# A change to a kernel

A Trainium2 kernel in raw Bass. Each change is traced through the code before it is run; then its result is given, and at the end why.

## The inputs

From the reference program:

~~~python
D_MODEL = 1024
BATCH = 1
SEQ = 512
DEPTH = 2
CHUNK = 64
N_EVEN = (DEPTH + 1) // 2
N_ODD = DEPTH // 2
LRU_WIDTH = 512
LRU_BLOCKS = 8
LRU_BLOCK = LRU_WIDTH // LRU_BLOCKS
LRU_CONV = 4
LRU_C = 8.0
SB_HEADS = 8
SB_HEAD_DIM = 64
SB_WIDTH = SB_HEADS * SB_HEAD_DIM
SB_QBLOCK = 128
EVEN_IN = 2 * LRU_WIDTH + 3 * SB_WIDTH
EVEN_MIX = LRU_WIDTH + SB_WIDTH
SW_HEADS = 16
SW_KV_HEADS = 4
SW_GROUPS = SW_HEADS // SW_KV_HEADS
SW_HEAD_DIM = 64
SW_WINDOW = 128
SW_WINDOW_CHUNKS = SW_WINDOW // CHUNK
ODD_IN = (SW_HEADS + 2 * SW_KV_HEADS) * SW_HEAD_DIM
ROPE_THETA = 10000.0
D_FF = 2816
FFN_CONV = 3
RMS_EPS = 1e-6
kernel_name = "hybrid_rglru_stickbreak_swa_convffn"
~~~

The reference program's inputs, by name, type and shape:

~~~text
x: float32 [1, 512, 1024]
positions: int32 [1, 512]
even_w_in: float32 [1, 1024, 2560]
even_conv_w: float32 [1, 4, 512]
even_conv_b: float32 [1, 512]
lru_w_a: float32 [1, 8, 64, 64]
lru_b_a: float32 [1, 8, 64]
lru_w_x: float32 [1, 8, 64, 64]
lru_b_x: float32 [1, 8, 64]
lru_lambda: float32 [1, 512]
even_w_out: float32 [1, 1024, 1024]
odd_w_qkv: float32 [1, 1024, 1536]
odd_sinks: float32 [1, 16]
odd_w_o: float32 [1, 1024, 1024]
ffn_w_up: float32 [2, 1024, 5632]
ffn_conv_w: float32 [2, 3, 5632]
ffn_conv_b: float32 [2, 5632]
ffn_w_down: float32 [2, 2816, 1024]
norm_mix_pre: float32 [2, 1024]
norm_mix_post: float32 [2, 1024]
norm_ffn_pre: float32 [2, 1024]
norm_ffn_post: float32 [2, 1024]
~~~

## The kernel

This version passes the check below. Parts that the changes do not touch are left out, as marked.

~~~python
from contextlib import ExitStack
import numpy as np
import concourse.bass as bass
from concourse import mybir
F32 = mybir.dt.float32
F32R = mybir.dt.float32r
BF16 = mybir.dt.bfloat16
I32 = mybir.dt.int32
ALU = mybir.AluOpType
ACT = mybir.ActivationFunctionType
AX = mybir.AxisListType
P = 128
T = 512
D = 1024
DT = D // P
# ... lines 16 to 18 left out
HD = 64
# ... lines 20 to 27 left out
SCALE = HD ** -0.5
MASKED = -1e30
RING = 3
UK = 8
# ... lines 32 to 68 left out
SHIFT = 320
# ... lines 70 to 77 left out
def pre_sums(p):
    return (DT - 1) * p
# ... lines 80 to 95 left out
def build(nc, io, out):
    es = ExitStack()
    def sem(name):
        return es.enter_context(nc.semaphore(name))
    base = (nc.sbuf_base + 31) // 32 * 32
    where = [base]
    def at(name, shape, dt, offset):
        return nc.alloc_sbuf_tensor_at(name, shape, dt, offset=offset)
# ... lines 104 to 110 left out
    def place(name, shape, dt):
        t = at(name, shape, dt, where[0])
        where[0] += size(shape, dt)
        return t
    w_raw, w_lo, w_hi = [], [], []
    for s in range(RING):
        w_lo.append(at(f"w_lo{s}", [P, UK, 2, P], F32R, where[0]))
        w_raw.append(place(f"w_raw{s}", [P, UK, 2, P], F32))
        w_hi.append(place(f"w_hi{s}", [P, UK, 2, P], F32R))
        where[0] += SLOT_PAD
    x = place("x", [P, DT, T], F32)
    m_at = where[0]
    m = at("m", [P, DT, T], F32, m_at)
    hx_hi = place("hx_hi", [P, DT, T], F32R)
    hx_lo_f32 = at("hx_lo_f32", [P, DT, T], F32, where[0])
    hx_lo = place("hx_lo", [P, DT, T], F32R)
# ... lines 127 to 145 left out
    sumsq = place("sumsq", [P, T], F32)
    tmp0 = where[0]
    ug = place("ug", [P, T], F32)
    tri_mask = at("tri_mask", [P, 2 * P], F32, where[0])
# ... lines 150 to 160 left out
    sq = [at(f"sq{b}", [P, T], F32, tmp0 + (0, 2, 3)[b] * T * 4) for b in range(3)]
    diag = at("diag", [P, TT, P], F32, tmp0 + T * 4)
    class big:
        at_ = big0
    def inbig(name, shape, dt):
        t = at(name, shape, dt, big.at_)
# ... lines 167 to 176 left out
    q_at = big.at_
    qT = inbig("qT", [P, LT, T], F32)
    K_AT = [big.at_, sumsq_at, tmp0 + 2 * T * 4, tmp0 + 3 * T * 4]
    kT = [inbig("kT0", [P, T], F32), sumsq] + [at(f"kT{2 + i}", [P, T], F32, tmp0 + (2 + i) * T * 4) for i in range(2)]
    sp, sp_lo, sp_hi, z_s = [], [], [], []
    for e in range(2):
        sp_lo.append(at(f"sp_lo{e}", [P, SPAN], F32R, big.at_))
        sp.append(inbig(f"sp{e}", [P, SPAN], F32))
        z_s.append(at(f"z_s{e}", [P, SPAN], F32, big.at_))
        sp_hi.append(inbig(f"sp_hi{e}", [P, SPAN], F32R))
    tail, tail_lo, tail_hi = [], [], []
    for h in range(SB_HEADS):
        p = h // 2
        here = q_at + p * T * 4 if h % 2 == 0 else K_AT[p]
        tail.append(at(f"tail{h}", [P, TAIL], F32, here))
        tail_lo.append(at(f"tail_lo{h}", [P, TAIL], F32R, here))
        tail_hi.append(at(f"tail_hi{h}", [P, TAIL], F32R, big0 + (h % 2) * LT * T * 4 + p * T * 4))
    warm = at("warm", [P, HALF], F32, big0)
    lru0 = big.at_
    xc = inbig("xc", [P, LT, T], F32)
    ya_hi = at("ya_hi", [P, LT, T], F32R, big.at_)
    lru_a = at("lru_a", [P, LT, T], F32, big.at_)
    lru_r = inbig("lru_r", [P, LT, T], F32)
    ya_lo = at("ya_lo", [P, LT, T], F32R, big.at_)
    lru_i = inbig("lru_i", [P, LT, T], F32)
    gr = at("gr", [P, LT, T], F32, big.at_)
    xc_sw = at("xc_sw", [P, LT, T], F32, big.at_)
    lru_th = inbig("lru_th", [P, LT, T], F32)
    pos_i = at("pos_i", [P, T], I32, big.at_)
    assert big.at_ + T * 4 <= nc.sbuf_usable_end
    gate_w = at("gate_w", [P, 2, LT, P], F32, tables_at)
    ang, turns, angc = (at(n, [P, T], F32, big0 + (24 + i) * T * 4) for i, n in enumerate(("ang", "turns", "angc")))
    for layer in range(2):
        x_at = big0 + (1 + layer) * DT * T * 4
        w_lo.append(at(f"w_lo_x{layer}", [P, UK, 2, P], F32R, x_at))
        w_raw.append(at(f"w_raw_x{layer}", [P, UK, 2, P], F32, x_at))
        w_hi.append(at(f"w_hi_x{layer}", [P, UK, 2, P], F32R, x_at + DT * T * 4))
    shifted = []
    for s in range(RING):
        a = base + s * (2 * UK * 2 * P * 4 + SLOT_PAD) + SHIFT
        shifted.append((at(f"w_lo_s{s}", [P, UK, 2, P], F32R, a), at(f"w_raw_s{s}", [P, UK, 2, P], F32, a),
                        at(f"w_hi_s{s}", [P, UK, 2, P], F32R, a + UK * 2 * P * 4)))
    for slots, t in ((w_lo, hx_lo), (w_raw, hx_lo_f32)):
        for u in (U_LAST_OUT, U_OUT_END):
            assert OWN_SLOT.index(u) == len(slots) - RING
            slots.append(t[:, :, HALF:T].rearrange("p k (b n) -> p k b n", b=2))
    big.at_ = big0
    y_hi = inbig("y_hi", [P, DT, T], F32R)
    y_lo = inbig("y_lo", [P, DT, T], F32R)
    mix0 = big.at_
    big.at_ = mix0
    qr = inbig("qr", [P, KV, NCH, 2, CHUNK], F32)
    kk = at("kk", [P, KV, T], F32, tmp0)
    assert tmp0 + KV * T * 4 <= big0
    v1 = inbig("v1", [P, TT, KV * HD], F32)
    v1s = inbig("v1s", [P, TT, KV * HD], F32)
    rp, rsw = [], []
    for i in range(2):
        if i:
            w_hi.append(at("w_hi_o", [P, UK, 2, P], F32R, big.at_))
        rp.append([inbig(f"rp{i}{b}", [P, T], F32) for b in range(2)])
        rsw.append([inbig(f"rsw{i}{b}", [P, T], F32) for b in range(2)])
    w_hi.append(at("w_hi_e", [P, UK, 2, P], F32R, q_at))
    for lo, raw, hi in shifted:
        w_lo.append(lo)
        w_raw.append(raw)
        w_hi.append(hi)
    prob = [inbig(f"prob{b}", [P, 8, P], F32) for b in range(2)]
    probT = [inbig(f"probT{b}", [P, 8, P], F32) for b in range(2)]
    m_tok = at("m_tok", [P, TT, D], F32, m_at)
    x_tok = at("x_tok", [P, TT, D], F32, m_at + TT * D * 4)
    last_gain = at("last_gain", [P, D], F32, tables_at)
    ps = es.enter_context(nc.psum_tensor("ps", [P, 8 * T], F32))
    def bank(b, n=1):
        return ps[:, T * b:T * (b + n)]
# ... lines 252 to 261 left out
    def tokens_of(h):
        return slice(HALF * h, HALF * h + HALF)
# ... lines 264 to 278 left out
        return bank((6, 3)[h] if u == U_LAST_OUT else group_banks(group_of(u)) + h)
    S_BANKS, T_BANK, O_BANK = 4, 6, 7
    def half_bank(n):
        return n if n < 4 else 6 + n % 2
    def gate_bank(g):
        return bank(g % 3)
    SB_OUT = 3
    def sb_set(h):
        return 3 * (h % 2)
    warm_ready = sem("warm_ready")
    const_in, vec_in, pos_in, gates_in, sink_in = (sem(n) for n in (
        "const_in", "vec_in", "pos_in", "gates_in", "sink_in"))
    x_loaded = [sem(f"x_loaded{i}") for i in range(DT)]
    first_in = [sem(f"first_in{n}") for n in range(8)]
    first_hi, first_lo, pregain_in = sem("first_hi"), sem("first_lo"), sem("pregain_in")
    w_loaded = [sem(f"w_loaded{s}") for s in range(RING + len(OWN_SLOT))]
    up_first = sem("up_first")
    w_hi_done, w_lo_done, unit_done, group_evac = (sem(n) for n in (
        "w_hi_done", "w_lo_done", "unit_done", "group_evac"))
    half_mm, half_evac = sem("half_mm"), sem("half_evac")
    consts_cast = sem("consts_cast")
    hx_hi_done, hx_ready, post_t, x_new, m_first = (sem(n) for n in (
        "hx_hi_done", "hx_ready", "post_t", "x_new", "m_first"))
    sq_done, sum_done, ms_mm, std_done, rcol_done, diag_done, bc_mm, rbc_done = (sem(n) for n in (
        "sq_done", "sum_done", "ms_mm", "std_done", "rcol_done", "diag_done", "bc_mm", "rbc_done"))
    psq_done, psum_done, pms_mm, pstd_done, prcol_done, pdiag_done, pbc_mm = (sem(n) for n in (
        "psq_done", "psum_done", "pms_mm", "pstd_done", "prcol_done", "pdiag_done", "pbc_mm"))
    ahalf_mm, ahalf_evac = sem("ahalf_mm"), sem("ahalf_evac")
    psq_last = sem("psq_last")
    setup_v, setup_a = sem("setup_v"), sem("setup_a")
    xc_swapped = sem("xc_swapped")
    xc_center, xc_tap, gate_mm, gate_act, lru_act, lru_dve = (sem(n) for n in (
        "xc_center", "xc_tap", "gate_mm", "gate_act", "lru_act", "lru_dve"))
    y_hi_done, y_ready = sem("y_hi_done"), sem("y_ready")
    ya_hi_done, ya_ready, yb_hi_done, yb_ready = (sem(n) for n in ("ya_hi_done", "ya_ready", "yb_hi_done", "yb_ready"))
    z_mm, abs_done, exp_done, ln_done, sp_done, sp_hi_done, sp_lo_done = (sem(n) for n in (
        "z_mm", "abs_done", "exp_done", "ln_done", "sp_done", "sp_hi_done", "sp_lo_done"))
    cum_mm, w_done, av_mm = (sem(n) for n in ("cum_mm", "w_done", "av_mm"))
    tail_sum, tail_done, tail_hi_done, tail_lo_done = (sem(n) for n in ("tail_sum", "tail_done", "tail_hi_done", "tail_lo_done"))
    scaled, center, tapped, gelu_done, prod_done, g_hi_done, g_ready = (sem(n) for n in (
        "scaled", "center", "tapped", "gelu_done", "prod_done", "g_hi_done", "g_ready"))
    rope_sw = [[sem(f"rope_swapped{i}{b}") for b in range(2)] for i in range(2)]
    rope_raw, rope_tables, rope_cos, rope_mul, rope_done, v_shift, v_raw = (sem(n) for n in (
        "rope_raw", "rope_tables", "rope_cos", "rope_mul", "rope_done", "v_shift", "v_raw"))
    k_copied, sinkm_done = sem("k_copied"), sem("sinkm_done")
    s_mm, smax_done, negm_done, p_done, ex_done, sw_step, pn_done, pt_mm, pt_copied, o_mm = (sem(n) for n in (
        "s_mm", "smax_done", "negm_done", "p_done", "ex_done", "sw_step", "pn_done", "pt_mm", "pt_copied", "o_mm"))
    last_gain_in, xtok_mm, xtok_copied, mtok_mm, mtok_sq, mtok_done = (sem(n) for n in (
        "last_gain_in", "xtok_mm", "xtok_copied", "mtok_mm", "mtok_sq", "mtok_done"))
    tok_sum, tok_std, tok_rms, out_done, stored = (sem(n) for n in ("tok_sum", "tok_std", "tok_rms", "out_done", "stored"))
# ... lines 329 to 338 left out
        return t[:, bass.ds(i, 1), :].rearrange("p a t -> p (a t)") if not isinstance(i, int) else t[:, i, :]
    def sw_kw(s, c):
        return HD if s % 2 == 0 and c == 0 else P
    def by_head(t):
        return t.rearrange("p (h c) -> p h c", h=2)
    def y_tokens(t, s):
        kv, hf = s // 2, s % 2
        return t[:, 2 * kv:2 * kv + 2, HALF * hf:HALF * hf + HALF].rearrange("p g (c t) -> p g c t", t=CHUNK)
    def values_out():
        return bank(O_BANK).rearrange("p (c g t) -> p g c t", c=4, g=2)
    def split_at(layer, u):
        return {0: u + 4, 1: None, 2: None}.get(u - U_UP[layer], u + 2)
    block = es.enter_context(nc.Block())
    def first_piece(n):
        return n % 2, slice(2 * (n // 2), 2 * (n // 2) + 2)
    def piece_signal(n, early, done):
        return done if n >= 6 else early
    def piece_wait(engine, n, early, done):
        if n >= 6:
            engine.wait_ge(done, n - 5)
        else:
            engine.wait_ge(early, n + 1)
    @block.sync
    def _(sp_):
        def slot_free(u, i=None, per=0):
            if i is not None:
                sp_.wait_ge(unit_done, i * per + (u - RING + 1))
            elif slot_before(u) >= 0:
                sp_.wait_ge(unit_done, slot_before(u) + 1)
        def load(u, src, dst=None):
            sp_.dma_start(w_raw[buffer(u)][:] if dst is None else dst, src).then_inc(w_loaded[slot(u)], 16)
        def cols(w, c0):
            return w[c0 // (2 * P)]
        def whole(s, k=UK):
            return w_raw[s][:, 0:k].rearrange("p k b n -> p k (b n)")
        def load_cols(u, w, c0):
            slot_free(u)
            load(u, cols(w, c0), whole(buffer(u)))
        w_in, w_qkv = io["even_w_in"], io["odd_w_qkv"]
        order = [1024, 1536, 2048, 0, 256, 1280, 1792, 2304, 512, 768]
        def load_x(i):
            sp_.dma_start(x[:, i, :], io["x_t"][P * i:P * i + P, :]).then_inc(x_loaded[i], 16)
        def load_piece(n):
            u, ks = first_piece(n)
            sp_.dma_start(w_raw[u][:, ks].rearrange("p k b n -> p k (b n)"),
                          cols(w_in, order[u])[:, ks]).then_inc(first_in[n], 16)
        for q in range(4):
            load_x(2 * q)
            if q:
                load_x(2 * q + 1)
            load_piece(2 * q)
            load_piece(2 * q + 1)
            if q == 0:
                load_x(1)
        sp_.dma_start(const[:], io["consts"][:, 0:2 * P + 2]).then_inc(const_in, 16)
        sp_.dma_start(tri_mask[:], io["consts"][:, 2 * P + 2:4 * P + 2]).then_inc(const_in, 16)
        sp_.dma_start(vec[:, 16:], io["vectors"][:, 16:]).then_inc(vec_in, 16)
        load_cols(2, w_in, order[2])
        sp_.dma_start(pos_i[:], io["positions"][0:1, :].broadcast_to([P, T])).then_inc(pos_in, 16)
        sp_.dma_start(sink_row[:], io["odd_sinks"][0:1, :].broadcast_to([P, 16])).then_inc(sink_in, 16)
        for g, name in enumerate(("lru_w_a", "lru_w_x")):
            wv = io[name][0].rearrange("(i a) c d -> a c i d", a=2)
            for a in range(2):
                r = HD * (a if g == 0 else 1 - a)
                sp_.dma_start(gate_w[r:r + HD, g, :, HD * a:HD * a + HD], wv[a]).then_inc(gates_in, 16)
        for u in range(3, N_IN):
            load_cols(u, w_in, order[u])
            if u == 8:
                sp_.wait_ge(xc_tap, 3 * LT)
                for a in range(2):
                    r = HD * (1 - a)
                    sp_.dma_start(xc_sw[r:r + HD], xc[HD * a:HD * a + HD]).then_inc(xc_swapped, 16)
        for layer in range(2):
            if layer == 1:
                def swap_halves(i):
                    for b in range(2):
                        sp_.wait_ge(rope_raw, 2 * i + b + 1)
                        for a in range(4):
                            c = a ^ 1
                            sp_.dma_start(rsw[i % 2][b][32 * a:32 * a + 32, :], rp[i % 2][b][32 * c:32 * c + 32, :]).then_inc(rope_sw[i % 2][b], 16)
# ... lines 419 to 424 left out
                sp_.wait_ge(rope_done, 4)
                for kv in range(KV):
                    a, b = kv % 2, 1 - kv % 2
                    sp_.dma_start(kk[HD * b:HD * b + HD, kv, :], kk[HD * a:HD * a + HD, kv, :]).then_inc(k_copied, 16)
                sp_.wait_ge(v_raw, 4)
                sp_.dma_start(v1s[0:64, 1:TT, :], v1[64:128, 0:TT - 1, :]).then_inc(v_shift, 16)
                sp_.dma_start(v1s[64:128, 1:TT, :], v1[0:64, 1:TT, :]).then_inc(v_shift, 16)
                for i in (2, 3, 4):
                    swap_halves(i)
                    load_cols(U_OUT[1] + i - 2, io["odd_w_o"], 256 * (i - 2))
                sp_.wait_ge(unit_done, U_QKV + N_QKV)
                load_cols(U_LAST_OUT, io["odd_w_o"], 768)
                sp_.wait_ge(rope_done, 12)
                sp_.dma_start(last_gain[:], io["norm_ffn_post"][1:2, :].broadcast_to([P, D])).then_inc(last_gain_in, 16)
            if layer == 0:
                for j in range(N_OUT):
                    if U_OUT[0] + j == U_OUT_END:
                        sp_.wait_ge(unit_done, N_IN)
                    load_cols(U_OUT[0] + j, io["even_w_out"], 256 * j)
            w_up = io["ffn_w_up"][layer]
# ... lines 445 to 447 left out
            if layer == 0:
                sp_.wait_ge(av_mm, PAIRS)
            else:
                sp_.wait_ge(o_mm, SW_STEPS)
            for j in range(4):
                load_up(U_UP[layer] + j, j)
            with sp_.Fori(0, 6) as i:
                for j in range(RING):
                    load_up(U_UP[layer] + 4 + j, i * RING + (4 + j), i)
            if layer == 1:
                w_down = io["ffn_w_down_1"]
                for half in range(2):
                    for c, (k0, k1) in enumerate(WIDE_K):
                        u = U_DOWN[1] + len(WIDE_K) * half + c
                        slot_free(u)
                        load(u, w_down[half, :, k0:k1], wide(w_raw[buffer(u)])[:, 0:k1 - k0])
                continue
            w_down = io["ffn_w_down_0"]
            def load_down(u, c, i, per=0):
                k0, k1 = DOWN_K[c]
                slot_free(u, i if per else None, per)
                column = bass.ds(i, 1) if per else slice(i, i + 1)
                load(u, w_down[column, :, k0:k1].rearrange("a p k n -> p (a k) n"), whole(buffer(u), k1 - k0))
            with sp_.Fori(0, 3) as i:
# ... lines 472 to 475 left out
        for t in range(TT):
            for h in range(2):
                half = slice(h * D // 2, (h + 1) * D // 2)
                sp_.wait_ge(out_done, 2 * t + h + 1)
                sp_.dma_start(out[0, P * t:P * t + P, half], m_tok[:, t, half]).then_inc(stored, 16)
        sp_.wait_ge(stored, 16 * 2 * TT)
    @block.gpsimd
    def _(pool):
        def pre_norm(p):
            for i in range(1, DT):
                pool.wait_ge(sq_done, DT * p + i + 1)
                if i == 1:
                    if p:
                        pool.wait_ge(pms_mm, 2 * p)
                    ins = pool.tensor_tensor(sumsq[:], sq[0][:], sq[1][:], ALU.add)
                else:
                    pool.wait_ge(sum_done, pre_sums(p) + i - 1)
                    ins = pool.tensor_tensor(sumsq[:], sumsq[:], sq[i % 2][:], ALU.add)
                ins.then_inc(sum_done, 1)
        def whole_sums(bi, n):
            for i in range(1, n):
                pool.wait_ge(psq_done, post_squares(bi) + i + 1)
                if i == 1:
                    pool.wait_ge(ms_mm, bi + 1)
                    ins = pool.tensor_tensor(sumsq[:], sq[0][:], sq[1][:], ALU.add)
                else:
                    pool.wait_ge(psum_done, post_sums(bi) + i - 1)
                    ins = pool.tensor_tensor(sumsq[:], sumsq[:], sq[i % 3][:], ALU.add)
                ins.then_inc(psum_done, 1)
        def half_sums(bi, h):
            for j in range(2):
                q = 2 + 3 * h + j
                pool.wait_ge(psq_done, post_squares(bi) + q + 1)
                for b in range(2):
                    pool.wait_ge(psum_done, post_sums(bi) + 1 + 6 * h + 2 * j + b)
                    pool.tensor_tensor(sumsq[:, tokens_of(h)], sumsq[:, tokens_of(h)], sq[q % 3][:, tokens_of(b)], ALU.add).then_inc(psum_done, 1)
        def last_sum(bi, h):
            q = last_square(bi, h)
            pool.wait_ge(psq_done, post_squares(bi) + q + 1)
            pool.wait_ge(psum_done, post_sums(bi) + (5 + 2 * h if bi == 1 else 5 + 6 * h))
            pool.tensor_tensor(sumsq[:, tokens_of(h)], sumsq[:, tokens_of(h)], sq[q % 3][:, 0:HALF], ALU.add).then_inc(psum_done, 1)
            if h == 0:
                pool.wait_ge(psq_last, 2 * bi + 1)
                pool.wait_ge(psum_done, post_sums(bi) + 6)
                pool.tensor_tensor(sumsq[:, 0:HALF], sumsq[:, 0:HALF], sq[q % 3][:, HALF:T], ALU.add).then_inc(psum_done, 1)
        pre_norm(0)
        whole_sums(0, 2)
        half_sums(0, 0)
        last_sum(0, 0)
        half_sums(0, 1)
        last_sum(0, 1)
        pre_norm(1)
        whole_sums(1, 6)
        last_sum(1, 0)
        last_sum(1, 1)
        pre_norm(2)
        whole_sums(2, 2)
        half_sums(2, 0)
        half_sums(2, 1)
        last_sum(2, 1)
        pre_norm(3)
    @block.scalar
    def _(act):
        def split_hi(u, k=UK, i=None, per=RING, cnt=0):
            s = slot(u)
            at_ = loaded_at(u)
            act.wait_ge(w_loaded[s], at_ if i is None else i * cnt + at_)
            act.activation(w_hi[buffer(u)][:, 0:k], w_raw[buffer(u)][:, 0:k], ACT.Copy).then_inc(w_hi_done, 1)
        def square(p, i, src):
            if i >= 2:
                act.wait_ge(sum_done, pre_sums(p) + max(1, i - 2))
            elif p:
                act.wait_ge(pms_mm, 2 * p)
            act.activation(sq[i % 2][:], src, ACT.Square).then_inc(sq_done, 1)
# ... lines 550 to 552 left out
        def post_square(bi, q, src):
# ... lines 554 to 561 left out
            if q in (last_square(bi, 0), last_square(bi, 1)):
                act.activation(sq[q % 3][:, 0:HALF], src[:, 0:HALF], ACT.Square).then_inc(psq_done, 1)
                act.activation(sq[q % 3][:, HALF:T], src[:, HALF:T], ACT.Square).then_inc(psq_last, 1)
                return
            act.activation(sq[q % 3][:], src, ACT.Square).then_inc(psq_done, 1)
        def post_root(bi, h):
            act.wait_ge(pms_mm, 2 * bi + h + 1)
            act.activation(std[:, 2 * h:2 * h + 2], bank(7)[:, 2 * h:2 * h + 2], ACT.Sqrt, scale=1.0 / D, bias=eps).then_inc(pstd_done, 1)
        eps = narrow[:, 9, 0:1]
        def first_split_hi(n):
            u, ks = first_piece(n)
            act.wait_ge(first_in[n], 16)
            act.activation(w_hi[u][:, ks], w_raw[u][:, ks], ACT.Copy).then_inc(piece_signal(n, first_hi, w_hi_done), 1)
        def first_hx_hi(i):
            act.wait_ge(x_loaded[i], 16)
            act.activation(hx_hi[:, i, :], x[:, i, :], ACT.Identity, scale=gain(0, 0, i)).then_inc(hx_hi_done, 1)
        act.dma_start(vec[:, 0:16], io["vectors"][:, 0:16]).then_inc(pregain_in, 16)
        act.preload_act_table_set("sqrt_and_others")
        act.wait_ge(pregain_in, 16)
        first_hx_hi(0)
        first_split_hi(0)
        first_split_hi(1)
        first_hx_hi(1)
        for i in range(2, DT):
            if i % 2 == 0:
                first_split_hi(i)
            first_hx_hi(i)
            if i % 2 == 0:
                first_split_hi(i + 1)
            square(0, i - 2, x[:, i - 2, :])
        for i in (DT - 2, DT - 1):
            square(0, i, x[:, i, :])
        split_hi(2)
        root(0)
        act.wait_ge(setup_v, 1)
        act.activation(narrow[:, 1, 0:LT], narrow[:, 0, 0:LT], ACT.Exp, scale=-1.0).then_inc(setup_a, 1)
        def sines():
            act.wait_ge(setup_v, 3)
            act.activation(sin_t[:], ang[:], ACT.Sin).then_inc(setup_a, 1)
            act.activation(cos_t[:], angc[:], ACT.Sin).then_inc(setup_a, 1)
        def z_of(h):
            return bank(sb_set(h), 3)[:, 0:SPAN]
# ... lines 604 to 717 left out
        def boundary(bi, which, layer, last, splits):
            def hi(h, i):
                act.wait_ge(x_new, 2 * DT * bi + DT * h + i + 1)
# ... lines 721 to 731 left out
            for i in range(DT):
# ... lines 733 to 740 left out
            for i in range(DT):
# ... lines 742 to 752 left out
        def ffn_up(layer, j, u, i=None):
# ... lines 754 to 756 left out
            if i is not None or j or layer:
                act.wait_ge(prod_done, f)
            act.activation(cg[:], ug[:], ACT.Identity, scale=col(ffn_vec(layer, 2, j)), bias=col(ffn_vec(layer, 3, j))).then_inc(center, 1)
            act.wait_ge(group_evac, evacuated(g) if i is None else i * RING + evacuated(g))
            if i is not None or j or layer:
# ... lines 762 to 764 left out
            if v is not None:
# ... lines 766 to 770 left out
        def token_squares(half, t):
# ... lines 772 to 777 left out
            act.activation(sq[t % 2][:], wide_bank(half, t), ACT.Square, accum_out=narrow[:, t, half:half + 1]).then_inc(mtok_sq, 1)
# ... lines 779 to 873 left out
    def _(dve):
        def split_lo(u, k=UK, i=None):
            s = buffer(u)
            dve.wait_ge(w_hi_done, u + 1 if i is None else i * RING + (u + 1))
            dve.tensor_tensor(w_lo[s][:, 0:k], w_raw[s][:, 0:k], w_hi[s][:, 0:k], ALU.subtract).then_inc(w_lo_done, 1)
        def split_lo_part(u, k0, k1):
            s = buffer(u)
            dve.wait_ge(w_hi_done, u + 1)
            ins = dve.tensor_tensor(w_lo[s][:, k0:k1], w_raw[s][:, k0:k1], w_hi[s][:, k0:k1], ALU.subtract)
            if k1 == UK:
                ins.then_inc(w_lo_done, 1)
        def split_columns(u):
            s = buffer(u)
            dve.wait_ge(w_hi_done, u + 1)
            for b, done in enumerate((up_first, w_lo_done)):
                dve.tensor_tensor(w_lo[s][:, :, b], w_raw[s][:, :, b], w_hi[s][:, :, b], ALU.subtract).then_inc(done, 1)
        def inverse_rms(p):
# ... lines 891 to 895 left out
            for t in range(TT):
                ins = dve.tensor_scalar(diag[:, t, :], ident, rcol[:, t:t + 1], None, ALU.mult)
            ins.then_inc(diag_done, 1)
        def post_inverse(bi, h):
# ... lines 900 to 902 left out
            for t in (2 * h, 2 * h + 1):
                ins = dve.tensor_scalar(diag[:, t, :], ident, rcol[:, t:t + 1], None, ALU.mult)
            ins.then_inc(pdiag_done, 1)
        def spread(p):
            dve.wait_ge(bc_mm, p + 1)
            dve.tensor_copy(rbc[:], bank(6 if p else 4)).then_inc(rbc_done, 1)
        dve.memset(narrow[:, 9, 0:1], EPS)
        dve.memset(warm[:], 1.0).then_inc(warm_ready, 1)
        def first_split_lo(n):
            u, ks = first_piece(n)
            piece_wait(dve, n, first_hi, w_hi_done)
            dve.tensor_tensor(w_lo[u][:, ks], w_raw[u][:, ks], w_hi[u][:, ks], ALU.subtract).then_inc(piece_signal(n, first_lo, w_lo_done), 1)
        def first_hx_lo(i):
            dve.wait_ge(hx_hi_done, i + 1)
            dve.scalar_tensor_tensor(out=hx_lo[:, i, :], in0=x[:, i, :], scalar=gain(0, 0, i), in1=hx_hi[:, i, :],
                                     op0=ALU.mult, op1=ALU.subtract).then_inc(hx_ready, 1)
        dve.wait_ge(pregain_in, 16)
        first_hx_lo(0)
        first_split_lo(0)
        first_split_lo(1)
        first_hx_lo(1)
        for i in range(2, DT):
            if i % 2 == 0:
                first_split_lo(i)
            first_hx_lo(i)
            if i % 2 == 0:
                first_split_lo(i + 1)
        dve.wait_ge(const_in, 32)
        dve.tensor_scalar(tri_r[:], tri, -1.0, None, ALU.mult)
        dve.tensor_scalar(ones_r[:], ones, -1.0, None, ALU.mult)
        dve.tensor_copy(ident_r[:], ident)
        dve.tensor_copy(mask_r[:], mask).then_inc(consts_cast, 1)
        dve.wait_ge(vec_in, 16)
        lam = vec[:, V_LAM:V_LAM + LT]
        dve.scalar_tensor_tensor(out=narrow[:, 0, 0:LT], in0=lam, scalar=-1.0, in1=lam, op0=ALU.mult, op1=ALU.max).then_inc(setup_v, 1)
        split_lo(2)
        inverse_rms(0)
        spread(0)
        chain = sem("setup_chain")
        made = [0]
        def step(ins):
            made[0] += 1
            ins.then_inc(chain, 1)
            dve.wait_ge(chain, made[0])
        def rotary_angles():
# ... lines 948 to 955 left out
            step(dve.tensor_scalar(turns[:], ang[:], float(1 / (2 * np.pi)), magic, ALU.mult, ALU.add))
            step(dve.tensor_scalar(turns[:], turns[:], -magic, None, ALU.add))
            for c in (c1, c2, c3):
                step(dve.scalar_tensor_tensor(out=ang[:], in0=turns[:], scalar=-c, in1=ang[:], op0=ALU.mult, op1=ALU.add))
            step(dve.tensor_scalar(turns[:], ang[:], float(np.pi / 2), -2 * float(np.pi), ALU.is_gt, ALU.mult))
            step(dve.scalar_tensor_tensor(out=angc[:], in0=ang[:], scalar=float(np.pi / 2), in1=turns[:], op0=ALU.add, op1=ALU.add))
            step(dve.tensor_scalar(ang[:], ang[:], pi, -pi, ALU.min, ALU.max))
            dve.tensor_scalar(angc[:], angc[:], pi, -pi, ALU.min, ALU.max).then_inc(setup_v, 1)
        def softplus_lambda():
            e, s, s2, q = (narrow[:, r, 0:LT] for r in (1, 2, 3, 4))
            dve.wait_ge(setup_a, 1)
            step(dve.tensor_scalar(s, e, 2.0, None, ALU.add))
# ... lines 968 to 971 left out
            for k in (15, 13, 11, 9, 7, 5, 3):
                step(dve.scalar_tensor_tensor(out=q, in0=q, scalar=1.0 / k, in1=s2, op0=ALU.add, op1=ALU.mult))
            step(dve.scalar_tensor_tensor(out=q, in0=q, scalar=1.0, in1=s, op0=ALU.add, op1=ALU.mult))
            step(dve.tensor_scalar(s, vec[:, V_LAM:V_LAM + LT], -1.0, 0.0, ALU.mult, ALU.max))
            step(dve.scalar_tensor_tensor(out=q, in0=q, scalar=2.0, in1=s, op0=ALU.mult, op1=ALU.add))
# ... lines 977 to 988 left out
        def sb_softplus(h):
            dve.wait_ge(ln_done, h + 1)
            t = sp[h % 2]
            dve.scalar_tensor_tensor(out=t[:], in0=z_of(h), scalar=0.0, in1=t[:], op0=ALU.max, op1=ALU.add).then_inc(sp_done, 1)
# ... lines 993 to 996 left out
        def sb_tail(h):
            t = sp[h % 2]
            dve.wait_ge(sp_done, h + 1)
            dve.tensor_tensor(tail[h][:, 0:2 * P], t[:, T + P:T + TAIL], t[:, 2 * P:T], ALU.add).then_inc(tail_sum, 1)
            dve.wait_ge(tail_sum, h + 1)
            dve.tensor_tensor(tail[h][:, 2 * P:TAIL], t[:, 2 * T + P:SPAN], tail[h][:, P:2 * P], ALU.add).then_inc(tail_done, 1)
# ... lines 1003 to 1020 left out
        def evac_v(n, c0):
            half_done(n)
            for t in (2 * (n % 2), 2 * (n % 2) + 1):
                ins = dve.tensor_scalar(v0[:, t, c0:c0 + 256], bank(half_bank(n))[:, 256 * (t % 2):256 * (t % 2) + 256], rcol[:, t:t + 1], None, ALU.mult)
            ins.then_inc(half_evac, 1)
# ... lines 1026 to 1030 left out
        def taps(t):
            dve.wait_ge(xc_center, t + 1)
            for s in range(1, 4):
                if s > 1:
                    dve.wait_ge(xc_tap, 3 * t + s - 1)
                dve.scalar_tensor_tensor(out=xc[:, t, s:], in0=(ug, uv)[t % 2][:, 0:T - s], scalar=col(V_CONV + 4 * (3 - s) + t),
                                         in1=xc[:, t, s:], op0=ALU.mult, op1=ALU.add).then_inc(xc_tap, 1)
# ... lines 1038 to 1060 left out
        for p in range(PAIRS):
# ... lines 1062 to 1089 left out
            if p == 2:
# ... lines 1091 to 1094 left out
                dve.scalar_tensor_tensor(out=lru_th[:], in0=xc[:], scalar=1.0, in1=lru_th[:], op0=ALU.add, op1=ALU.mult).then_inc(lru_dve, 1)
# ... lines 1096 to 1103 left out
                for t in range(LT):
                    dve.tensor_tensor_scan(out=xc[:, t, :], data0=lru_a[:, t, :], data1=lru_i[:, t, :], initial=0.0,
                                           op0=ALU.mult, op1=ALU.add).then_inc(lru_dve, 1)
# ... lines 1107 to 1121 left out
        def m_copy(bi, i, u):
            for b in range(2):
                dve.wait_ge(psq_done, post_squares(bi) + 2 * i + b + 1)
                ins = dve.tensor_copy(m[:, 2 * i + b, :], bank(group_banks(group_of(u)) + b))
            ins.then_inc(group_evac, 1)
        def last_half_a_sum(bi):
            q = last_square(bi, 0)
            for b, squared in enumerate((psq_done, psq_last)):
                dve.wait_ge(squared, 2 * bi + 1 if b else post_squares(bi) + q + 1)
                dve.wait_ge(psum_done, post_sums(bi) + 5 + b)
                dve.tensor_tensor(sumsq[:, 0:HALF], sumsq[:, 0:HALF], sq[q % 3][:, tokens_of(b)], ALU.add).then_inc(psum_done, 1)
# ... lines 1133 to 1138 left out
        def boundary(bi, post, pre, last, splits):
            def normed(h, i):
# ... lines 1141 to 1146 left out
                if i:
                    dve.wait_ge(x_new, 2 * DT * bi + DT * h + i)
                dve.scalar_tensor_tensor(out=bank(6 + h)[:, HALF:T], in0=m[:, i, tokens_of(h)], scalar=gain(*post, i),
                                         in1=bank(6 + h)[:, 0:HALF], op0=ALU.mult, op1=ALU.mult).then_inc(post_t, 1)
            def add(h, i):
                dve.wait_ge(post_t, 2 * DT * bi + DT * h + i + 1)
                dve.tensor_tensor(x[:, i, tokens_of(h)], x[:, i, tokens_of(h)], bank(6 + h)[:, HALF:T], ALU.add).then_inc(x_new, 1)
            def lo(h, i):
                dve.wait_ge(hx_hi_done, DT + 2 * DT * bi + DT * h + i + 1)
# ... lines 1156 to 1158 left out
            for h in range(2):
                dve.wait_ge(pbc_mm, 2 * bi + h + 1)
                for i in range(2):
                    normed(h, i)
                    add(h, i)
                for i in range(DT):
# ... lines 1165 to 1167 left out
                    if i + 2 < DT:
                        normed(h, i + 2)
                        add(h, i + 2)
# ... lines 1171 to 1182 left out
        def ffn_up(layer, j, u, i=None):
# ... lines 1184 to 1186 left out
            dve.wait_ge(unit_done, u + 1 if i is None else i * RING + (u + 1))
            if i is not None or j or layer:
# ... lines 1189 to 1191 left out
            for s in (1, 2):
                for b, (src, dst) in enumerate(((ug, cg), (uv, cv))):
# ... lines 1194 to 1197 left out
                    dve.scalar_tensor_tensor(out=dst[:, s:], in0=src[:, 0:T - s], scalar=col(ffn_vec(layer, 2 - s, j + FT * b)),
                                             in1=dst[:, s:], op0=ALU.mult, op1=ALU.add).then_inc(tapped, 1)
            v = split_at(layer, u)
            if i is None and j == 3:
                split_columns(v)
            elif v is not None:
# ... lines 1204 to 1209 left out
        def token_gains(half, t):
# ... lines 1211 to 1213 left out
            if half == 1:
                dve.tensor_tensor(narrow[:, t, 4:5], narrow[:, t, 0:1], narrow[:, t, 1:2], ALU.add).then_inc(tok_sum, 1)
            cols = slice(T * half, T * half + T)
            dve.tensor_tensor(m_tok[:, t, cols], wide_bank(half, t), last_gain[:, cols], ALU.mult).then_inc(mtok_done, 1)
# ... lines 1218 to 1223 left out
            dve.wait_ge(xtok_copied, DT)
            for h in range(2):
                part = slice(h * D // 2, (h + 1) * D // 2)
                dve.scalar_tensor_tensor(out=m_tok[:, t, part], in0=m_tok[:, t, part], scalar=rcol[:, t:t + 1],
                                         in1=x_tok[:, t, part], op0=ALU.mult, op1=ALU.add).then_inc(out_done, 1)
# ... lines 1229 to 1262 left out
        def rope_finish(i):
            u = ROPE_UNITS[i]
            r, sw = rp[i % 2], rsw[i % 2]
            for b in range(2):
                src = out_tile(u, group_banks(group_of(u)), b)
                dve.wait_ge(rope_sw[i % 2][b], 64 * (i // 2 + 1))
                if i == 0:
                    ins = dve.tensor_tensor(halves(r[b][:]), src, halves(cos_t[:]), ALU.mult)
                else:
                    ins = dve.scalar_tensor_tensor(out=halves(r[b][:]), in0=src, scalar=SCALE, in1=halves(cos_t[:]),
                                                   op0=ALU.mult, op1=ALU.mult)
                ins.then_inc(rope_cos, 1)
                dve.tensor_tensor(sw[b][:], sw[b][:], sin_t[:], ALU.mult).then_inc(rope_mul, 1)
            for b in range(2):
                dve.wait_ge(rope_cos, 2 * i + b + 1)
                dve.wait_ge(rope_mul, 2 * i + b + 1)
                if i == 0:
                    for h in range(2):
                        hh = slice(HD * h, HD * h + HD)
                        dve.tensor_tensor(kk[hh, 2 * b + h, :], r[b][hh, :], sw[b][hh, :], ALU.add).then_inc(rope_done, 1)
                else:
                    chunks = [t[b][:].rearrange("p (c t) -> p c t", t=CHUNK) for t in (r, sw)]
                    dve.tensor_tensor(qr[:, i - 1, :, b, :], chunks[0], chunks[1], ALU.add).then_inc(rope_done, 1)
        def sink_of(t, s):
            return by_head(t[:])[:, :, s // 2:s // 2 + 1].broadcast_to([P, 2, 4])
        def sw_max(s):
# ... lines 1289 to 1302 left out
            dve.tensor_tensor(by_head(narrow[:, o + 3, 0:8]), sink_of(sink, s), top, ALU.add).then_inc(sinkm_done, 1)
        def sw_norm(s):
            o = 4 * (s % 2)
            dve.wait_ge(ex_done, s + 1)
            dve.tensor_tensor(narrow[:, o + 1, 0:8], narrow[:, o + 1, 0:8], narrow[:, o + 2, 0:8], ALU.add).then_inc(sw_step, 1)
# ... lines 1308 to 1348 left out
    def _(pe):
# ... lines 1350 to 1353 left out
        def unit_ready(u, i=None):
            pe.wait_ge(w_lo_done, u + 1 if i is None else i * RING + (u + 1))
        def banks_free(g, i=None):
            if i is not None:
# ... lines 1358 to 1366 left out
        def weights(u, k, b):
            s = buffer(u)
            return w_hi[s][:, k, b, :], w_lo[s][:, k, b, :]
        def columns(u, ks, src, b0, k_first=0, k_last=UK - 1, koff=0, signal_first=False, hooks=None):
            for b in range(2):
                for k in ks:
# ... lines 1373 to 1379 left out
        def tokens(u, b0, hooks):
            s = buffer(u)
            for t in range(TT):
                dst = ps[:, T * b0 + 256 * t:T * b0 + 256 * t + 256]
                tt = slice(P * t, P * t + P)
                for k in range(UK):
                    if (t, k) in hooks:
                        hooks[t, k]()
                    r = [w[s][:, k].rearrange("p b n -> p (b n)") for w in (w_hi, w_lo)]
# ... lines 1389 to 1393 left out
        def mean_square(p):
            if p:
                pe.wait_ge(pstd_done, 2 * p)
            pe.wait_ge(sum_done, pre_sums(p + 1))
            for t in range(TT):
                last = pe.matmul(bank(7)[:, t:t + 1], sumsq[:, P * t:P * t + P], ones[:, 0:1], start=t == 0, stop=t == TT - 1)
            last.then_inc(ms_mm, 1)
        def post_mean_square(bi, h):
# ... lines 1402 to 1409 left out
            for t in (2 * h, 2 * h + 1):
                c = P * (t - 2 * h)
                srcs = (sumsq[:, P * t:P * t + P], sq[q % 3][:, HALF + c:HALF + c + P])[0:h + 1]
                for i, src in enumerate(srcs):
                    last = pe.matmul(bank(7)[:, t:t + 1], src, ones[:, 0:1], start=i == 0 and t == 2 * h, stop=i == h and t == 2 * h + 1)
            last.then_inc(pms_mm, 1)
# ... lines 1416 to 1426 left out
        def first_step():
            pe.wait_ge(hx_hi_done, 1)
            for u in range(2):
                piece_wait(pe, u, first_hi, w_hi_done)
# ... lines 1431 to 1435 left out
                piece_wait(pe, u, first_lo, w_lo_done)
# ... lines 1437 to 1446 left out
                            last.then_inc(half_mm, 1)
                    if k == UK - 1:
                        last.then_inc(unit_done, 1)
        def unit(u, src, i=None, hooks=None):
            g = group_of(u)
            banks_free(g, i)
            unit_ready(u, i)
            columns(u, range(UK), src, group_banks(g), signal_first=src is y, hooks=hooks).then_inc(unit_done, 1)
        def keep_warm(n):
            for _ in range(n):
                pe.matmul(bank(4)[:, 0:HALF], warm[:, 0:P], warm[:], start=True, stop=True)
        pe.wait_ge(warm_ready, 1)
        keep_warm(5)
        def start_ready(k):
            pe.wait_ge(hx_ready, k + 1)
            if k % 2 == 0:
                piece_wait(pe, k, first_lo, w_lo_done)
                piece_wait(pe, k + 1, first_lo, w_lo_done)
        first_two(start_ready)
        def half(n, between=None):
            u, b = n // 2, n % 2
            dst = bank(half_bank(n))
            if n == 5:
                pe.wait_ge(std_done, 1)
            if n >= 6:
                pe.wait_ge(half_evac, n - 1)
            unit_ready(u)
            if u in (2, 7):
                for t in (2 * b, 2 * b + 1):
                    tt = slice(P * t, P * t + P)
                    for k in range(UK):
                        if between:
                            between(UK * (t % 2) + k)
                        r = [w[buffer(u)][:, k].rearrange("p b n -> p (b n)") for w in (w_hi, w_lo)]
# ... lines 1481 to 1490 left out
        def sb_z(p):
# ... lines 1492 to 1496 left out
            for j, q in [(j, j + n) for n in range(TT) for j in range(TT - n)]:
                for e in range(2):
                    rows = slice(HD * e, HD * e + HD)
# ... lines 1500 to 1506 left out
        def sb_cum(h):
            z = ps[:, T * sb_set(h):T * sb_set(h) + SPAN]
            for part, done in ((sp_hi[h % 2], sp_hi_done), (sp_lo[h % 2], sp_lo_done)):
                pe.wait_ge(done, h + 1)
                for c, n in ((0, T), (T, T), (2 * T, 2 * P)):
                    pe.matmul(z[:, c:c + n], tri_r[:], part[:, c:c + n], start=False, stop=c == 0 and part is sp_lo[h % 2],
# ... lines 1513 to 1515 left out
            for part in (tail_hi[h], tail_lo[h]):
                pe.matmul(z[:, 2 * T:SPAN], ones_r[:], part[:, 0:2 * P], start=False, stop=part is tail_lo[h], skip_group_check=True)
                last = pe.matmul(z[:, T + TAIL:2 * T], ones_r[:], part[:, 2 * P:TAIL], start=False, stop=part is tail_lo[h], skip_group_check=True)
# ... lines 1519 to 1533 left out
        def lru_gate(t):
# ... lines 1535 to 1540 left out
            for g, src in enumerate((xc, xc_sw)):
                for a in range(2):
                    rows = slice(HD * (a if g == 0 else 1 - a), HD * (a if g == 0 else 1 - a) + HD)
                    cols = slice(HD * a, HD * a + HD)
                    last = pe.matmul(gate_bank(2 * t + g)[cols, :], gate_w[rows, g, t, cols], src[rows, t, :], start=True, stop=True)
                last.then_inc(gate_mm, 1)
        def lru_gates(k):
            t = {0: 0, 2: 1, 3: 2, 4: 3}.get(k)
            if t is not None:
# ... lines 1550 to 1554 left out
        def out_whole(layer, ks, first=False, end=False):
            u = U_OUT[layer]
            for k in ks:
                for b in range(2):
                    last = three(bank(group_banks(group_of(u)) + b), *weights(u, k, b), *mixer_out(layer, k),
                                 first and k == ks[0], end and k == ks[-1])
                    if end and k == ks[-1] and b == 0:
# ... lines 1562 to 1564 left out
        def out_half(layer, j, h, k, first, last):
            u = U_OUT[layer] + j
            hi, lo = mixer_out(layer, k)
            for b in range(2):
                dst = out_half_bank(u, h)[:, tokens_of(b)]
                ins = three(dst, *weights(u, k, b), hi[:, tokens_of(h)], lo[:, tokens_of(h)], first and b == 0, last and b == 1)
            return ins
        def down_half(u, h, k, k0):
            for b in range(2):
                dst = bank(group_banks(group_of(u)) + h)[:, tokens_of(b)]
                ins = three(dst, *weights(u, k - k0, b), g_hi[:, k, tokens_of(h)], g_lo[:, k, tokens_of(h)],
                            k == 0 and b == 0, k == FT - 1 and b == 1)
            return ins
        def first_half(u, h, k):
            for b in range(2):
                dst = bank(group_banks(group_of(u)) + h)[:, tokens_of(b)]
                ins = three(dst, *weights(u, k, b), hx_hi[:, k, tokens_of(h)], hx_lo[:, k, tokens_of(h)], k == 0 and b == 0,
                            k == UK - 1 and b == 1)
            return ins
# ... lines 1584 to 1616 left out
        def out_halves(layer):
            bi = 2 * layer
            for h in range(2):
                step = 0
                for j in (1, 2, 3):
# ... lines 1622 to 1628 left out
                    for k in {(0, 1): rest, (1, 1): range(6, UK)}.get((layer, j), range(UK)):
# ... lines 1630 to 1656 left out
        def first_units(bi, u):
            a_copied, evac = a_halves(bi) + (1 if bi == 1 else 3), evacuated(group_of(u) - 1)
            pe.wait_ge(ahalf_evac, a_copied)
            for j in range(2):
                unit_ready(u + j)
                for k in range(UK):
# ... lines 1663 to 1666 left out
                    pe.wait_ge(hx_ready, DT + 2 * DT * bi + k + 1)
                    first_half(u + j, 0, k)
            pe.wait_ge(group_evac, evac)
            for k in range(UK):
                pe.wait_ge(hx_ready, 2 * DT + 2 * DT * bi + k + 1)
# ... lines 1672 to 1709 left out
        def wide_part(half, t, c):
            u = U_DOWN[1] + len(WIDE_K) * half + c
            k0, k1 = WIDE_K[c]
            r_hi, r_lo = wide(w_hi[buffer(u)]), wide(w_lo[buffer(u)])
# ... lines 1714 to 1724 left out
        def last_down():
# ... lines 1726 to 1741 left out
            pe.wait_ge(xtok_copied, DT)
# ... lines 1743 to 1753 left out
        def sw_scores(s):
# ... lines 1755 to 1761 left out
            for c in range(4):
                kw = sw_kw(s, c)
                k0 = max(CHUNK * (4 * hf + c - 1), 0)
                for h in range(2):
                    rows = slice(HD * h, HD * h + HD)
# ... lines 1767 to 1793 left out
        def out_first(ks):
            out_whole(1, ks, first=ks[0] == 0)
        def out_a(j, ks):
            for k in ks:
                last = out_half(1, j, 0, k, k == 0, k == UK - 1)
            if ks[-1] == UK - 1:
                last.then_inc(ahalf_mm, 1)
        def out_b(j, ks):
            for k in ks:
# ... lines 1803 to 1893 left out
def _weights(inputs):
    laid_out = {name: _by_columns(inputs[name][0]) for name in ("even_w_in", "even_w_out", "odd_w_qkv", "odd_w_o")}
# ... lines 1896 to 1899 left out
def kernel(**inputs):
# ... lines 1901 to 1903 left out
    arrays, io = {}, {}
    laid_out = {"consts": _consts(), "vectors": _vectors(inputs), "x_t": inputs["x"][0].T, **_weights(inputs)}
    for name in _INS + list(laid_out):
        a = np.ascontiguousarray(laid_out[name] if name in laid_out else inputs[name])
        arrays[f"in_{name}"] = a
        io[name] = nc.dram_tensor(f"in_{name}", a.shape, mybir.dt.from_np(a.dtype), kind="ExternalInput").ap()
    out = nc.dram_tensor("out", (1, T, D), F32, kind="ExternalOutput").ap()
    build(nc, io, out)
    r = run_bass_kernel_spmd(nc, [arrays], core_ids=[0])
    return r.results[0]["out"]
~~~

## The check

Each version is built for the chip and then run in the instruction-level simulator with its race detector on. The run must end, and the outputs must be finite and agree with the reference within bounds. A version can fail by a data race, a semaphore race, a deadlock, NaN or inf, wrong values, a read of memory that it has not written, or a refusal by the build. The simulator fills memory that was never written with NaN and refuses most reads of bytes that still belong to an earlier tile.

## Change 1, to the kernel above

~~~diff
--- before.py
+++ after.py
@@ -236,7 +236,7 @@
             w_hi.append(at("w_hi_o", [P, UK, 2, P], F32R, big.at_))
         rp.append([inbig(f"rp{i}{b}", [P, T], F32) for b in range(2)])
         rsw.append([inbig(f"rsw{i}{b}", [P, T], F32) for b in range(2)])
-    w_hi.append(at("w_hi_e", [P, UK, 2, P], F32R, q_at))
+    w_hi.append(at("w_hi_e", [P, UK, 2, P], F32R, q_at - SHIFT))
     for lo, raw, hi in shifted:
         w_lo.append(lo)
         w_raw.append(raw)
~~~

### Trace

1. The diff has one hunk, one line. `w_hi_e`, the F32R buffer `[P, UK, 2, P]`, moves from `q_at` to `q_at - SHIFT`, with `SHIFT = 320`. Shape, dtype, its place in the `w_hi` list, semaphores and PSUM banks are unchanged. Only SBUF bytes change.

2. Which unit uses the buffer? `w_hi` is filled with 3 ring slots, 2 `w_hi_x` slots, `w_hi_o`, `w_hi_e`, then 3 shifted ones, so `w_hi_e` is index 6. `w_lo` and `w_raw` get 3 ring, 2 `x`, then the loop over `(U_LAST_OUT, U_OUT_END)`, which gives indices 5 and 6. The buffer therefore holds the high part of `U_OUT_END`, a late unit of `even_w_out`.

3. Size and legality. 8 * 2 * 128 * 4 = 8192 bytes per partition. `qT` is `[P, LT, T]`, with LT = 512/128 = 4, so 4 * 512 * 4 = 8192: before the change `w_hi_e` covered exactly `qT`. Now it covers [q_at - 320, q_at + 7872). The start moves by 320, a multiple of 32, so F32R alignment holds. The end retreats, so nothing runs past the limit. Hence no refusal from space or alignment.

4. Are the bytes at and above `q_at` still safe? They are a subset of the former ones, and `qT` with the even tails over it was already ordered against this writer. That part closes.

5. Who owns the 320 bytes below `q_at`? The `inbig` calls just before `q_at = big.at_` are left out (lines 167 to 176). Printed offsets constrain the place. `tail_hi` occupies big0 to big0 + 16 KiB. `ang`, `turns`, `angc` sit at big0 + 48 KiB to 54 KiB. SPAN is 1280 (`(0, T), (T, T), (2 * T, 2 * P)`), so after `q_at` come qT 8 KiB, kT0 2 KiB and four 5 KiB pieces for sp and sp_hi: 30 KiB to `lru0`. If the angle scratch ends where `lru0` begins, q_at = big0 + 24 KiB, leaving 8 KiB at big0 + 16 KiB, the size of `v0` (4 tiles by 512 columns). This is an inference that fits, not a printed line.

6. A printed neighbour for that place: `x_at = big0 + (1 + layer) * DT * T * 4`, which for layer 0 is big0 + 16 KiB. `w_raw_x0` and `w_lo_x0` take 8192 bytes there, ending at big0 + 24 KiB. Under step 5, the last 320 bytes of these are the first 320 of `w_hi_e`: k = 0, b = 0, columns 0 to 79.

7. Does something order the load of `w_raw_x0` behind the reads of `w_hi_e`? The sync queue runs `sp_.wait_ge(av_mm, PAIRS)`, then `load_up` for j in 0..3, the four prefetched units that a ring of three cannot hold alone. The body of `load_up` is left out. Without a loop index `i`, `slot_free` only waits when `slot_before(u) >= 0`, and an own slot would have no earlier unit. The printed gate is the end of attention. `out_half` reads `weights(u, k, b)` of the output units for k up to 7, and the `yb` half of the mixer is only available after the last AV products. So matmuls on `w_hi_e` would still lie ahead when the DMA may start. The DMA write then meets PE reads and no semaphore links them.

8. The earlier side: `split_hi(U_OUT_END)` writes the buffer on ScalarE after its load, which waits `unit_done >= N_IN`, long before the last AV product. If `v0` lies below, the overwritten bytes are tile 3, columns 432 to 511, heads 6 and 7. Freeing `qT` and its tails needs the score and cumulative matmuls, not `av_mm`; the AV matmul of the last pair comes later still. Whether that split waits for `av_mm` is on an unprinted line.

9. Could the 320 bytes be padding? `SLOT_PAD` is added only after ring slots; no pad appears in the printed big-region code, whose tensors follow one another. The `shifted` slots add SHIFT inside that ring pad, which does not exist here. The Trainium skill, on the architecture, states that engines run in parallel and synchronise only through semaphores, so an overlap needs a wait of its own.

10. Weighing: everything at or above `q_at` is safe; the 320 bytes below have another owner, live during or just after attention. Wrong output columns could follow as well, but the unordered overlap would be reported first. The forecast is a data race, with the neighbour's identity inferred from offsets.

Verdict before the run: it fails with a data race (chance of passing: 9 in 100).

### Result

The version failed with a data race.

~~~text
RaceCondition: Single-core race (core 0)
WRITE(w_hi_e_173) without proper synchronization with prior op WRITE(w_raw_x0_144) that updates w_loaded3 to 16, but this WRITE only waited on w_loaded3 >= 0. The prior op is SDMA packets on HWDGE queue of SP (qSPDynamicHW) engines 0,1,2,3,4,5,6,7,8,9,10,11,12,13,14,15 (#39 on engine 0).
Prior Instruction I-236 :  SP DMACopy wait:S[av_mm]>=4 out=[dt.float32@w_raw_x0_144_set:[[2048, 128], [1, 2048]]] in=[dt.float32@in_ffn_w_up_set:[[2048, 128], [1, 2048]]] queue=qSPDynamicHW mode=Copy oob_is_err=True cce_op=AluOpType.bypass single_packet=False ant_dge_precooked=True  update:S[w_loaded3]+=16
Current Instruction I-905 : ACT Activation wait:S[w_loaded6]>=16 out=[dt.float32r@w_hi_e_173_set:[[2048, 128], [1, 2048]]] in=[dt.float32@hx_lo_f32_61_set+256:[[4096, 128], [512, 8], [1, 256]], 0, 1, 0] func=ActivationFunctionType.Copy  update:S[w_hi_done]++1
~~~

## Trying a fix

Steps 6 and 7 found the overlap and missing order. The DMA (`w_raw_x0`, `av_mm` >= 4, `w_loaded3`) meets the ScalarE split into `w_hi_e` (`w_loaded6` >= 16). Both neighbours belong to x0, so `w_hi_e` must go up by SHIFT, with `w_hi_x0` following.

~~~diff
--- before.py
+++ after.py
@@ -211,5 +211,5 @@
         w_lo.append(at(f"w_lo_x{layer}", [P, UK, 2, P], F32R, x_at))
         w_raw.append(at(f"w_raw_x{layer}", [P, UK, 2, P], F32, x_at))
-        w_hi.append(at(f"w_hi_x{layer}", [P, UK, 2, P], F32R, x_at + DT * T * 4))
+        w_hi.append(at(f"w_hi_x{layer}", [P, UK, 2, P], F32R, x_at + DT * T * 4 + (1 - layer) * SHIFT))
     shifted = []
     for s in range(RING):
@@ -237,5 +237,5 @@
         rp.append([inbig(f"rp{i}{b}", [P, T], F32) for b in range(2)])
         rsw.append([inbig(f"rsw{i}{b}", [P, T], F32) for b in range(2)])
-    w_hi.append(at("w_hi_e", [P, UK, 2, P], F32R, q_at - SHIFT))
+    w_hi.append(at("w_hi_e", [P, UK, 2, P], F32R, q_at + SHIFT))
     for lo, raw, hi in shifted:
         w_lo.append(lo)
~~~

The 320-byte offset stays, directed upward, and the three buffers become disjoint. `w_hi_e` gains the first 320 bytes of `kT0` and `tail1`, whose last use precedes that of `tail6`, already under the buffer. `w_hi_x0` gains 320 bytes of `sp_hi0`, which it already overlapped, and its split follows a load behind `av_mm`. No count changes. The risk is a left-out alias or a split ordered more narrowly than is likely; a pass is favoured. Chance of passing: 84 in 100.

The patched version passed the check.

The pass bears out disjoint ranges, a cure with no wait added; it was not run on a chip. "must go up by SHIFT" is too strong: the kernel above passes with `q_at`. The patch gives up the downward direction of the move. The message reports the overlap with `w_raw_x0`, but the exact distance from `w_hi_e` to both x0 neighbours, and the last uses of `kT0` and `tail1`, rest on left-out lines. The `w_hi_x0` edit was not tested alone. By the same inferred offsets, the end of the moved `w_hi_e` also covers the first 320 bytes of `w_raw_x1` and `qr`, which layer 1 uses; the try does not list them, and the check found no race there.

## Why change 1 failed

The rule, from the DMA and architecture skill pages, is that engines run in parallel and only a completed semaphore count shows that DMA data landed. Before the change, separate bytes protected these two writes, so they needed no wait between them.

A chip could be harmed too, depending on the order of the two writes. In the reported order the split overwrites raw FFN weights; if the DMA lands after the split but before the output matmuls read, it overwrites the high part instead (chip not run).

The trace in hindsight. Steps 6 and 7 decided it: the neighbour and the gate they name are both in the message.

Step 7's "The DMA write then meets PE reads" is not the reported pair, which is a DMA write and a ScalarE write. PE reads may race as well; not run.

Step 8 is false in "long before the last AV product" as far as it dates the split: the reported split came after a DMA that had waited for the end of attention. Its `v0` harm is thus not what was met.

Step 5's place for `q_at` rested on left-out lines; the reported overlap supports it, and the pass of the patched version agrees with it. The `v0` identity stays a guess. Step 9 is too strict in "an overlap needs a wait of its own": an existing chain of waits can order the accesses, as it did for `w_hi_e` over `qT`. The message also settles step 7's doubt about `slot_free`: the load shows only the `av_mm` wait.

To carry over. When a buffer at a hand-set offset moves, list every alias covering the newly taken bytes, including buffers placed by a separate formula such as `x_at`, and check that each pair of accesses to shared bytes with at least one write is ordered, by a semaphore, an explicit drain, or a chain of waits and queue order that covers completion.
